# A change to a kernel

A Trainium2 kernel in raw Bass. Each change is traced through the code before it is run; then its result is given, and at the end why.

## The inputs

From the reference program:

~~~python
D_MODEL = 1024
BATCH = 1
SEQ = 512
DEPTH = 2
N_A = DEPTH // 2
N_B = DEPTH - N_A
HEAD_DIM = 64
MEM_LEN = 256
N_MEM_HEADS = 4
MEM_WIDTH = N_MEM_HEADS * HEAD_DIM
MIX_WIDTH = D_MODEL - MEM_WIDTH
CONV_CH = MIX_WIDTH
CONV_WIDTH = 31
N_FOX_HEADS = MIX_WIDTH // HEAD_DIM
D_FF = 2816
FFN_CONV_WIDTH = 3
BLOCK_Q = 128
RMS_EPS = 1e-6
LN_EPS = 1e-5
GRID_W = 64
CHUNK = 128
Q_BLOCK = 128
D_A = D_MODEL // 2
H_A = 8
HD_A = D_A // H_A
D_B = D_MODEL // 2
H_B = D_B // HEAD_DIM
KV_HEADS = 2
Q_PER_KV = H_B // KV_HEADS
D_KV = KV_HEADS * HEAD_DIM
ROPE_AXIS_DIM = HEAD_DIM // 2
ROPE_THETA = 10000.0
EPS = 1e-6
SPLITS = (D_A, D_A, D_A, D_B, D_KV, D_KV, D_B)
D_IN = sum(SPLITS)
D_MIX = D_A + D_B
_drawn_inputs = setup_inputs
def setup_inputs(seed=0):
    out = dict(first_inputs(seed))
    for name, value in second_inputs(seed + 1).items():
        if name != "x":
            out[name + "_2"] = value
    return out
def setup_inputs(seed=0):
    import zlib
    import numpy as np
    out = dict(_drawn_inputs(seed))
    spreads = {}
    factors = {'ln_b': 2.724, 'g_mem': 6.029, 'ln_a_b_2': 3.948, 'q_norm_g_2': 8.0, 'k_norm_g_2': 8.0}
    for name, (base, spread) in spreads.items():
        noise = np.random.default_rng([zlib.crc32(name.encode()), seed]).standard_normal(out[name].shape)
        drawn = base * np.exp(spread * noise) if base else spread * noise
        out[name] = __import__('jax').numpy.asarray(drawn.astype(out[name].dtype))
    for name, factor in factors.items():
        out[name] = (out[name] * factor).astype(out[name].dtype)
    return out
~~~

## The kernel

This version passes the check below. Parts that the changes do not touch are left out, as marked.

~~~python
from contextlib import ExitStack
import concourse.bass as bass
from concourse import mybir
P = 128
T = 512
TM = 256
D = 1024
KT = D // P
HD = 64
MIX = 768
MT = MIX // P
CW = 31
# ... lines 13 to 21 left out
UNIT = KT * P
SLOTS = 4
LINE = 256
AHEAD = SLOTS - 1
# ... lines 26 to 38 left out
U_QM0 = U_MEM0 + 4
U_GLU = U_QM0 + 2
# ... lines 41 to 45 left out
QM_UNIT, Q_UNIT, F_UNIT = 0, 2, 2 + MT
K_UNIT = (9, 10, 12, 14, 16, 18)
V_UNIT = (11, 13, 15, 17, 19, 20)
B_UNITS = F_UNIT + 1 + 2 * MT
U_OUT1 = U_B + B_UNITS
U_UP1 = U_OUT1 + KT
U_DN1 = U_UP1 + UP_UNITS
U_IN2 = U_DN1 + DOWN_UNITS
# ... lines 54 to 60 stand in the diff
L2_UNITS = IN2_UNITS + KT
UNITS = U_IN2 + 2 * L2_UNITS
def accs_before(u):
    n = u
    for first in (U_DN0, U_DN1):
        inside = min(max(u - first, 0), DOWN_UNITS)
        n -= inside - inside // DOWN_PER_TILE
    return n
# ... lines 69 to 76 stand in the diff
                    ("qn0", 1), ("qn1", 1), ("kn0", 1), ("kn1", 1)):
        PARAMS[name] = at
# ... lines 79 to 84 stand in the diff
        self.sem, self.engine, self.n, self.at = sem, engine, 0, 0
    def did(self, ins):
        self.n += 1
        ins.then_inc(self.sem, 1)
        return ins
    def wait(self):
        self.engine.wait_ge(self.sem, self.at + self.n)
    def link(self, ins):
        self.did(ins)
        self.wait()
def two_blocks(nc, wstream, xT, memT, params, consts, rope, wsT, sbT, post_rows, out):
# ... lines 96 to 100 left out
    MUL, ADD, SUB = ALU.mult, ALU.add, ALU.subtract
    ctx = ExitStack()
    with ctx:
        start = (nc.sbuf_base + 31) // 32 * 32
        cursor = [start]
        def put(name, shape, dt, at=None):
# ... lines 107 to 110 left out
            where = cursor[0] if at is None else at
# ... lines 112 to 116 left out
        xs_hi = put("xs_hi", [P, KT, T], f32r)
        xs_lo = put("xs_lo", [P, KT, T], f32r)
        raw = [put(f"raw{s}", [P, UNIT], f32) for s in range(SLOTS)]
        w_hi = [put(f"w_hi{s}", [P, KT, P], f32r) for s in range(SLOTS)]
        w_lo = [put(f"w_lo{s}", [P, KT, P], f32r) for s in range(SLOTS)]
# ... lines 122 to 143 left out
        par = put("par", [P, N_PARAMS], f32)
        g_in = put("g_in", [P, KT], f32)
# ... lines 146 to 172 left out
        def col(name, k=0):
            return par[:, PARAMS[name] + k:PARAMS[name] + k + 1]
# ... lines 175 to 182 left out
        glu = take("glu", [P, MT, T + CW - 1])
# ... lines 184 to 188 left out
        mem_kv0 = take("mem_kv0", [P, 4, TM])
# ... lines 190 to 193 left out
        sqm_sum = take("sqm_sum", [P, TM])
        rstd_m = take("rstd_m", [P, TM])
        gate = [take(f"gate{i}", [P, T]) for i in range(2)]
# ... lines 197 to 226 left out
        banks = ctx.enter_context(nc.psum_tensor("banks", [P, 8, T], f32))
        two_banks = [banks[:, 2 * i:2 * i + 2, :] for i in range(4)]
        bank = [two_banks[i // 2][:, i % 2, :] for i in range(8)]
# ... lines 230 to 234 left out
        b_mix = bank[7]
# ... lines 236 to 242 left out
        def turned_head(k):
            return bank[2 + k % HEAD_BANKS][:, 0:HEAD]
# ... lines 245 to 247 left out
        b_first = bank[2:6]
        b_second = [bank[6], bank[7], bank[0], bank[1]]
        g_post = qk[:, 0:2, :]
        def x_tokens(q, c):
            return x[:, QT * c:QT * c + QT, q * P:(q + 1) * P]
        def w_rows(w, slot, half):
            return w[slot][:].rearrange("p k c -> p (k c)")[:, half * T:(half + 1) * T]
# ... lines 255 to 260 stand in the diff
        first_summed = sem("first_summed")
        ln_rows_up = sem("ln_rows_up")
        ln_rows_down = sem("ln_rows_down")
        x_in = [sem(f"x_in{i}") for i in range(4)]
        mem_in = [sem("mem_in0"), sem("mem_in1")]
        l2_in = sem("l2_in")
        unit_in = [sem(f"unit_in{s}") for s in range(SLOTS)]
        unit_hi = sem("unit_hi")
        unit_lo = sem("unit_lo")
        unit_used = sem("unit_used")
        acc_free = sem("acc_free")
        consts_b = sem("consts_b")
        g_in_ok = sem("g_in_ok")
        split_hi = sem("split_hi")
# ... lines 275 to 280 left out
        cast_down = sem("cast_down")
        x_new = sem("x_new")
        sum_up = sem("sum_up")
        dve_did = sem("dve_did")
# ... lines 285 to 298 left out
        vt_up = sem("vt_up")
# ... lines 300 to 331 left out
        xs_free = sem("xs_free")
# ... lines 333 to 343 left out
        def attention(name, heads, causal, q_of, k_of, v_of, pt, keys, gates, tile0, read, banks=tight):
# ... lines 345 to 359 left out
        def mem_attention(name, qm, kv, vm, pt, read, banks=tight):
# ... lines 361 to 365 left out
        (SP_A, SP_YA, SP_F0, SP_Q, SP_KV, SP_YF, SP_F1, SP_C0, SP_YC0, SP_C1, SP_C1_LAST, SP_YC1) = range(12)
        XF_A, XF_O0, XF_Q, XF_KV, XF_O1, XF_C = range(6)
        att_m0 = mem_attention("m0", qm0, mem_kv0, vm0, [pt0], lambda p: (o_down, p + 1), spaced)
# ... lines 369 to 408 left out
            count += tiles if name not in ("mem", "x", "ln") else 0
# ... lines 410 to 413 left out
        cast_no = {}
        count = 0
        for name in STATS:
            cast_no[name] = count
            count += 5 if name[:2] == "qk" else 1
        QK_ORDER = (4, 0, 1, 2, 3)
        def cast_bank(name, nth=0):
            if name[:2] == "qk":
                return bank[6 - nth % 2]
            return b_mix if name in ("ln0", "ln1") else bank[5] if name == "pre0" else bank[6]
        def x_parts(l, q, c):
            return 2 * QT * l + 2 * q + c + 1
        VT_M0, VT_M1, VT_F, VT_C0, VT_C1, VT_END = 0, 2, 4, 4 + MT, 5 + MT, 6 + MT
# ... lines 427 to 444 stand in the diff
            for u in range(groups * SLOTS, UNITS):
                sp.wait_ge(unit_lo, u - SLOTS + 1)
                sp.dma_start(raw[u % SLOTS][:], wstream[u]).then_inc(unit_in[u % SLOTS], 16)
            for q in range(QT):
                for c in range(2):
                    sp.wait_ge(x_new, x_parts(1, q, c))
                    sp.dma_start(out[:, q, c], o_sb(2 * q + c)).then_inc(out_done, 16)
            sp.wait_ge(out_done, 16 * KT)
        @block.gpsimd
        def _(pool):
            def low(s, u):
                pool.wait_ge(unit_hi, u + 1)
                nc.gpsimd.tensor_tensor(w_lo[s][:].rearrange("p k c -> p (k c)"), raw[s][:],
                                        w_hi[s][:].rearrange("p k c -> p (k c)").bitcast(f32),
                                        SUB).then_inc(unit_lo, 1)
# ... lines 460 to 470 left out
            def lows(first, end):
                n = (end - first) // SLOTS
                if n >= 2:
                    with pool.Fori(0, n) as g:
                        for j in range(SLOTS):
                            low((first + j) % SLOTS, g * SLOTS + first + j)
                    first += n * SLOTS
                for u in range(first, end):
                    low(u % SLOTS, u)
            def diagonals(t):
                if t >= 2:
                    pool.wait_ge(part_up, NQ * (t - 1))
                n, w0 = PE_TAPS[t], PARAMS["w_dw_a"] + t * CW + DVE_TAPS[t]
# ... lines 484 to 496 stand in the diff
                    for i in a_steps(j, k):
                        if i < att_m0.n:
                            scale_block(att_m0, i)
                if 6 <= j < 10:
                    diagonals(j - 4)
            lows(U_MEM1 + AHEAD, U_B + AHEAD)
            for j in range(B_UNITS):
                low((U_B + j + AHEAD) % SLOTS, U_B + j + AHEAD)
# ... lines 505 to 507 left out
            lows(U_OUT1 + AHEAD, U_IN2 + ATT_FIRST + AHEAD)
# ... lines 509 to 517 left out
        def _(act):
            A = nc.scalar.activation
            own = Tally(act_did, act)
            def high(u, g=0):
                s = u % SLOTS
                if u >= SLOTS:
                    act.wait_ge(unit_used, g * SLOTS + (u - SLOTS + 1))
                act.wait_ge(unit_in[s], g * 16 + (u // SLOTS + 1) * 16)
                A(w_hi[s][:].rearrange("p k c -> p (k c)"), raw[s][:], ACT.Copy).then_inc(unit_hi, 1)
# ... lines 527 to 530 left out
            def split(no, gain, source, ready=None):
                for k in range(KT):
# ... lines 533 to 535 left out
                    A(xs_hi[:, k, :], source(k), ACT.Copy, **kw).then_inc(split_hi, 1)
# ... lines 537 to 577 left out
            def odd_down(a, i):
# ... lines 579 to 583 left out
                A(pt_of(a, p)[1][:, 0:nt, qt * P:(qt + 1) * P], a.t[1][:, 0:nt * P].rearrange("p (k q) -> p k q", q=P),
                  ACT.Copy).then_inc(at_pt_odd, 1)
            def out_high(a):
                def hook(p):
                    act.wait_ge(at_o, 2 * (a.p0 + p) + 2)
                    A(xs_hi[:, a.tile0 + p, :], a.o[(a.p0 + p) % len(a.o)][:], ACT.Copy).then_inc(split_hi, 1)
                return hook
            def values_down(no, dst, src_bank):
                act.wait_ge(vt_up, no + 1)
                A(dst, src_bank, ACT.Copy).then_inc(vt_down, 1)
            def ffn(l, up, dn, name):
# ... lines 595 to 597 left out
                with act.Fori(0, FT // 2) as g:
                    for j in range(2):
# ... lines 600 to 604 left out
                        for e, (src, dst) in enumerate(((u_g, t_g), (u_v, t_v))):
                            act.wait_ge(acc_free, g * 4 + (acc0 + 2 * j + e + 1))
# ... lines 607 to 609 left out
                            A(dst[:], src[:, 2:T + 2], ACT.Identity, scale=par[:, bass.ds(ch * 3 + (w0 + 2), 1)],
                              bias=par[:, bass.ds(ch + b0, 1)]).then_inc(tap0, 1)
# ... lines 612 to 614 left out
                        A(hid_hi[:, pair, :], t_g[:], ACT.Copy).then_inc(h_hi, 1)
                for m in range(KT):
                    for c in range(DOWN_PER_TILE):
                        high_for(dn + m * DOWN_PER_TILE + c)
                    act.wait_ge(acc_free, accs_before(dn) + m + 1)
                    if l == 0:
                        square(name, m, x[:, m, :])
                        A(xs_hi[:, m, :], x[:, m, :], ACT.Copy, scale=col("g_mix1", m)).then_inc(split_hi, 1)
                    else:
# ... lines 624 to 654 stand in the diff
                            b_mix[:, 0:TM].rearrange("p (k c) -> p k c", c=P))
            def parts_down(t):
                if t:
                    act.wait_ge(fold_up, NQ * t)
                for i in range(NQ):
                    act.wait_ge(part_up, NQ * t + i + 1)
                    A(part[i][:], b_part[i][:], ACT.Copy).then_inc(part_down, 1)
            def gate_sigmoid(t):
                act.wait_ge(acc_free, U_GLU + 2 * t + 2)
# ... lines 664 to 676 stand in the diff
                        if 1 <= i <= att_m0.n:
                            odd_down(att_m0, i - 1)
            gate_sigmoid(MT - 1)
            high_for(U_MEM1)
            for p in range(2):
                tile_free(XF_A, U_MEM1 - 1, p)
                act.wait_ge(o_down, p + 1)
                A(xs_hi[:, p, :], qm0[:, p, :], ACT.Copy).then_inc(split_hi, 1)
# ... lines 685 to 688 left out
            A(chan_sum[:], bank[2][:], ACT.Copy).then_inc(ln_rows_down, 1)
            for t in range(MT):
                act.wait_ge(s_cent, t + 1)
                A(glu[:, t, 0:T], conv[:, t, :], ACT.Square).then_inc(ln_squared, 1)
# ... lines 693 to 695 left out
            A(rstd_ln[:], bank[4][:], ACT.Copy).then_inc(ln_rows_down, 1)
            high_for(U_OUT0)
            for t in range(MT):
                act.wait_ge(s_norm, t + 1)
                own.link(A(conv[:, t, :], conv[:, t, :], ACT.Silu, scale=col("ln_g", t), bias=col("ln_b", t)))
                if t == 0:
                    act.wait_ge(unit_used, U_MEM1)
                A(xs_hi[:, 2 + t, :], conv[:, t, :], ACT.Copy).then_inc(split_hi, 1)
            residual(U_OUT0, "f0", "g_ffn0", XF_O0)
            ffn(0, U_UP0, U_DN0, "b")
            def kv_high(k):
                tile_free(XF_Q, U_B + F_UNIT - 1, k)
                A(xs_hi[:, k, :], x[:, k, :], ACT.Copy, scale=col("g_kv", k)).then_inc(split_hi, 1)
            def y_high(k):
                tile_free(XF_KV, U_B + B_UNITS - 1, k)
                act.wait_ge(o_down, 2 + k + 1)
                src = qm1[:, k, :] if k < 2 else qf[:, k - 2, :]
                A(xs_hi[:, k, :], src, ACT.Copy).then_inc(split_hi, 1)
            def y_high_late(p):
                act.wait_ge(at_o, 2 * (att_f.p0 + p) + 2)
                tile_free(XF_KV, U_B + B_UNITS - 1, 2 + p)
                A(xs_hi[:, 2 + p, :], att_f.o[0][:], ACT.Copy).then_inc(split_hi, 1)
            for j in range(B_UNITS):
# ... lines 719 to 722 left out
                if j == F_UNIT + 1:
                    act.wait_ge(acc_free, accs_before(U_B) + F_UNIT + 1)
# ... lines 725 to 753 left out
            for l in range(2):
# ... lines 755 to 760 left out
                if l == 1:
                    squares_of_x(2)
                    for k in range(KT):
# ... lines 764 to 766 left out
                        A(xs_hi[:, k, HEAD:T], turned_last(k), ACT.Copy,
                          scale=col("pre_g1", k)).then_inc(split_hi, 1)
                    squares_of_x(3)
                a = att_g[l]
                no = (SP_YC0, SP_YC1)[l]
# ... lines 772 to 795 left out
                for j in range(3, IN2_UNITS):
# ... lines 797 to 834 left out
                    for t in range(3) if j == 3 else (j - 1,) if j <= 5 else ():
                        A(sq_qk[:, t, :], qk[:, t, :], ACT.Square).then_inc(q_sq, 1)
                        A(qk[:, t, :], qk[:, t, :], ACT.Copy,
                          scale=col(f"qn{l}" if t < 4 else f"kn{l}")).then_inc(q_gain, 1)
# ... lines 839 to 877 left out
                if l == 0:
                    for k in range(KT):
                        act.wait_ge(turned, QT - 1 + max(k - HEAD_BANKS + 1, 0))
                        A(xs_hi[:, k, 0:HEAD], turned_head(k), ACT.Copy,
                          scale=col("pre_g1", k)).then_inc(split_hi, 1)
# ... lines 883 to 885 left out
        def _(dve):
            V = nc.vector
            own = Tally(dve_did, dve)
# ... lines 889 to 891 left out
            def scaled(dst, u, width=T, by=None, factor=None, bank=None):
                src = take_acc(u, accs_before(u))
                if bank is not None:
                    src = bank
                by = rstd if by is None else by
                p = dst.shape[0]
                if factor is None:
                    V.tensor_tensor(dst, src[0:p, 0:width], by[0:p, 0:width], MUL).then_inc(acc_free, 1)
                else:
                    V.scalar_tensor_tensor(out=dst, in0=src[0:p, 0:width], scalar=factor, in1=by[0:p, 0:width],
                                           op0=MUL, op1=MUL).then_inc(acc_free, 1)
# ... lines 903 to 908 left out
            def add_square(name, k):
                base = norm_at[name][1]
                dve.wait_ge(squared, base + k + 1)
                src = (sq_va if name in ("ln0", "ln1") else sq)[(base + k) % 2][:]
# ... lines 913 to 920 left out
            def invert(name):
                n = stat_no[name]
                if name[:2] == "qk":
                    w, channels, eps = 40, HD, EPS_2
                else:
                    w = QT
                    _, _, channels, eps = NORMS[norm_at[name][0]]
                if name == "mem":
                    w = 2
                if name == "fin":
                    w = 2 * QT
                if name == "pre1":
                    dve.wait_ge(x_ss_ok, QT)
                else:
                    dve.wait_ge(stat_up, up_no[name] + 1)
                if n:
                    dve.wait_ge(cast_up, cast_no[name])
                m, t = (b_mix[:, TM + 64 * i:TM + 64 * i + w] for i in range(2))
                r = small[:, 0:w]
                sums = b_mix[:, 0:w] if name != "pre1" else x_ss[:]
                if name == "ln":
                    channels *= Q
                own.link(V.tensor_scalar(m, sums, 1.0 / channels, eps, MUL, ADD))
                if name == "fin":
                    own.link(V.tensor_scalar(r[:, 0:QT], m[:, 0:QT], EPS_2, None, MUL))
                    own.link(V.scalar_tensor_tensor(out=m[:, QT:w], in0=sums[:, QT:w], scalar=1.0 / channels,
                                                    in1=r[:, 0:QT], op0=MUL, op1=ADD))
                own.link(V.tensor_scalar(t.bitcast(i32), m.bitcast(i32), 1, None, ALU.arith_shift_right))
                own.link(V.tensor_scalar(r.bitcast(i32), t.bitcast(i32), -1.0, ROOT_BITS, MUL, ADD))
                for step in range(3):
                    own.link(V.tensor_tensor(t, m, r, MUL))
                    own.link(V.scalar_tensor_tensor(out=t, in0=t, scalar=-0.5, in1=r, op0=MUL, op1=MUL))
                    ins = V.scalar_tensor_tensor(out=r, in0=t, scalar=1.5, in1=r, op0=ADD, op1=MUL)
                    if step < 2:
                        own.link(ins)
                ins.then_inc(stat_inv, 1)
# ... lines 957 to 960 left out
            def low(no, gain, k):
                dve.wait_ge(split_hi, KT * no + k + 1)
                V.scalar_tensor_tensor(out=xs_lo[:, k, :], in0=x[:, k, :], scalar=col(gain, k),
                                       in1=xs_hi[:, k, :].bitcast(f32), op0=MUL, op1=SUB).then_inc(split_lo, 1)
            def residual(first, name, no, gain):
                for m in range(KT):
# ... lines 967 to 970 left out
                    src = take_acc(u, accs_before(u))
                    if u in (U_OUT0, U_OUT0 + 1):
                        src = bank[2 + m]
# ... lines 974 to 1022 left out
            def ffn(l, up, dn, name):
# ... lines 1024 to 1029 left out
                def pair_down(g, j, banks):
                    pair = g * 2 + j
                    n = g * 2 + (pairs0 + j)
                    for e, dst in enumerate((u_g, u_v)):
                        dve.wait_ge(unit_used, g * 4 + (up + 2 * j + e + 1))
                        V.tensor_tensor(dst[:, 2:T + 2], banks[e], rstd[:], MUL).then_inc(acc_free, 1)
# ... lines 1036 to 1049 left out
                    V.tensor_tensor(hid_lo[:, pair, :], t_g[:], hid_hi[:, pair, :].bitcast(f32),
                                    SUB).then_inc(h_lo, 1)
# ... lines 1052 to 1057 left out
                for m in range(KT):
                    dve.wait_ge(unit_used, dn + (m + 1) * DOWN_PER_TILE)
                    V.tensor_tensor(x[:, m, :], x[:, m, :], acc[(accs_before(dn) + m) % 2][:],
                                    ADD).then_inc(acc_free, 1)
# ... lines 1062 to 1064 left out
                    else:
                        add_square(name, 2 * m)
                        add_square(name, 2 * m + 1)
                        dve.wait_ge(split_hi, KT * SP_C0 + m + 1)
                        V.scalar_tensor_tensor(out=xs_lo[:, m, :], in0=x[:, m, :], scalar=g_in[:, m:m + 1],
                                               in1=xs_hi[:, m, :].bitcast(f32), op0=MUL, op1=SUB).then_inc(split_lo, 1)
            def layer_norm(name, base, src, n, total=b_vt[1], copies=1):
                dve.wait_ge(sum_up, base[0] + 1)
                for t in range(n):
                    V.scalar_tensor_tensor(out=src[:, t, :], in0=total[:], scalar=-1.0 / (n * P * copies), in1=src[:, t, :],
                                           op0=MUL, op1=ADD).then_inc(s_cent, 1)
            def partial_sum(dst, src, n):
                own.link(V.tensor_tensor(dst[:], src[:, 0, :], src[:, 1, :], ADD))
                for t in range(2, n):
                    if t < n - 1:
# ... lines 1080 to 1115 stand in the diff
                V.scalar_tensor_tensor(out=conv[:, t, :], in0=b_fold[:], scalar=col("b_dw_a", t), in1=conv[:, t, :],
                                       op0=ADD, op1=ADD).then_inc(conv_down, 1)
            def glu_product(t):
                dve.wait_ge(gate_ok, t + 1)
                V.scalar_tensor_tensor(out=glu[:, t, CW - 1:], in0=glu[:, t, CW - 1:], scalar=col("b_glu", t),
                                       in1=gate[t % 2][:], op0=ADD, op1=MUL).then_inc(glu_ok, 1)
                dve.wait_ge(glu_ok, t + 1)
            def conv_taps(t, first, end):
                even = {0: bank[7], 1: bank[7], 3: bank[2], 4: bank[2]}.get(t, chain[0])
                for tap in range(first, min(end, DVE_TAPS[t])):
# ... lines 1126 to 1129 left out
                    else:
                        dve.wait_ge(dve_did, own.n - 1)
                        own.did(V.scalar_tensor_tensor(out=c, in0=window, scalar=weight, in1=c, op0=MUL, op1=ADD))
                    if tap == DVE_TAPS[t] - 1:
                        own.wait()
                        own.link(V.tensor_tensor(conv[:, t, :], even[:], chain[1][:], ADD))
            def mem_out_down(p):
                dve.wait_ge(at_o, 2 * p + 2)
                V.tensor_copy(qm0[:, p, :], att_m0.o[0][:]).then_inc(o_down, 1)
            for j in range(2 * MT):
                t = j // 2 - 1
                if j >= 2 and j % 2 == 0:
                    own.wait()
                    glu_product(t)
                for k in range(KT):
                    at = KT * (j % 2) + k
                    for i in a_steps(j, k):
                        if i < att_m0.n:
                            maxima(att_m0, i)
                        if 1 <= i <= att_m0.n:
                            even_down(att_m0, i - 1)
                        if i < att_m0.n:
                            inverses(att_m0, i)
                        p = pair_ended(i)
                        if p is not None:
                            mem_out_down(p)
                    if t >= 0:
# ... lines 1157 to 1163 stand in the diff
            conv_finish(MT - 2)
            conv_finish(MT - 1)
            layer_norm("ln", (0,), conv, MT, bank[2], Q)
            for p in range(2):
                dve.wait_ge(split_hi, KT * SP_YA + p + 1)
                V.tensor_tensor(xs_lo[:, p, :], qm0[:, p, :], xs_hi[:, p, :].bitcast(f32), SUB).then_inc(split_lo, 1)
            for j in range(4):
                mem_down(mem_kv1, j, U_MEM1, acc[j // 2])
            invert("ln")
            spread("ln", rstd)
            for t in range(MT + 2):
                if t < MT:
                    V.tensor_tensor(conv[:, t, :], conv[:, t, :], rstd[:], MUL).then_inc(s_norm, 1)
                if t >= 2:
                    dve.wait_ge(split_hi, KT * SP_YA + t + 1)
                    V.tensor_tensor(xs_lo[:, t, :], conv[:, t - 2, :], xs_hi[:, t, :].bitcast(f32),
                                    SUB).then_inc(split_lo, 1)
# ... lines 1181 to 1186 left out
            def kv_low(k):
                dve.wait_ge(split_hi, KT * SP_KV + k + 1)
                V.scalar_tensor_tensor(out=xs_lo[:, k, :], in0=x[:, k, :], scalar=col("g_kv", k),
                                       in1=xs_hi[:, k, :].bitcast(f32), op0=MUL, op1=SUB).then_inc(split_lo, 1)
            def gate_sums():
                dve.wait_ge(f_act, 3)
                own.link(V.tensor_scalar(fl[2][:], fl[0][:], col("b_f"), 0.0, ADD, ALU.min))
# ... lines 1194 to 1197 left out
                for low in (slice(P // 4, P // 2), slice(3 * P // 4, P)):
                    V.tensor_tensor(gates[low, :], fl[3][low, :], gates[low, :].bitcast(f32), SUB).then_inc(f_done, 1)
# ... lines 1200 to 1203 left out
            def y_low(k):
                dve.wait_ge(split_hi, KT * SP_YF + k + 1)
                src = qm1[:, k, :] if k < 2 else qf[:, k - 2, :] if k < KT - 2 else att_f.o[0][:]
                V.tensor_tensor(xs_lo[:, k, :], src, xs_hi[:, k, :].bitcast(f32), SUB).then_inc(split_lo, 1)
# ... lines 1208 to 1250 left out
            def final_norm():
                dve.wait_ge(cast_up, cast_no["pre0"] + 1)
                for k in range(KT):
                    ins = V.scalar_tensor_tensor(out=x[:, k, :], in0=x[:, k, :], scalar=col("g_final", k),
                                                 in1=cast_bank("pre0")[:], op0=MUL, op1=MUL)
                ins.then_inc(cast_down, 1)
            for l in range(2):
# ... lines 1258 to 1264 left out
                no = (SP_YC0, SP_YC1)[l]
# ... lines 1266 to 1404 left out
        def _(pe):
# ... lines 1406 to 1410 left out
            def unit(u, a, hi=xs_hi, lo=xs_lo, width=T, first=None, hook=None, g=0, first_sem=None, lead=0,
                     before=(), freed=None, wait_acc=True,
                     dst=None):
                slot = u % SLOTS
                pe.wait_ge(unit_lo, g * SLOTS + (u + 1))
                if a >= 2 and wait_acc:
                    pe.wait_ge(acc_free, g * SLOTS + (a - 1))
                for k in range(KT):
                    for at, step in before:
                        if at == k:
                            step()
                    if first is not None:
                        pe.wait_ge(split_lo if first_sem is None else first_sem, first + min(k + lead, KT - 1) + 1)
                    last = products((acc[a % 2] if dst is None else dst)[:, 0:width], slot, k, hi[:, k, :], lo[:, k, :], k == 0, k == KT - 1)
                    if freed is not None and k < KT - 1:
                        last.then_inc(freed, 1)
                    if hook is not None and k in hook:
                        hook[k]()
                last.then_inc(unit_used, 1)
# ... lines 1430 to 1486 left out
            def part_unit(u, dst, first, columns, end, before=()):
# ... lines 1488 to 1494 left out
                if end:
                    last.then_inc(unit_used, 1)
            def enter_second(u, a):
# ... lines 1498 to 1500 left out
                for e in range(2):
                    pe.wait_ge(unit_lo, u + e + 1)
                    pe.wait_ge(acc_free, a - 1 + e)
# ... lines 1504 to 1507 left out
                pe.wait_ge(unit_lo, u + 3)
# ... lines 1509 to 1513 left out
            def enter_first(u, a):
                unit(u, a, first=KT * SP_C0, hook={KT - 1: lambda: stat("fin")})
                unit(u + 1, a + 1, hook={KT - 1: lambda: cast("fin", at=QT)})
                unit(u + 2, a + 2, hook={3: lambda: cast("pre0")}, wait_acc=False, dst=b_s[2])
            def stat(name, src=sq_sum, tiles=QT):
                if name in ("mem", "x"):
                    pe.wait_ge(first_summed, 1 if name == "mem" else 2)
                else:
                    _, base = norm_at[name]
                    count = NORMS[norm_at[name][0]][1]
                    pe.wait_ge(sq_added, base + count)
                n = stat_no[name]
                if n:
                    pe.wait_ge(stat_inv, n)
                for q in range(tiles):
                    last = MM(b_mix[:, q:q + 1], src[:, q * P:(q + 1) * P], ones[:, 0:1], start=True, stop=True)
                if name == "fin":
                    for q in range(tiles):
                        last = MM(b_mix[:, QT + q:QT + q + 1], sq_sum_fin[:, q * P:(q + 1) * P], ones[:, 0:1],
                                  start=True, stop=True)
                last.then_inc(stat_up, 1)
            def cast(name, tiles=QT, at=0):
                c = cast_no[name]
                pe.wait_ge(stat_inv, stat_no[name] + 1)
                if c:
                    pe.wait_ge(cast_down, c)
                for q in range(tiles):
                    last = nc.tensor.transpose(cast_bank(name)[:, q * P:(q + 1) * P],
                                               small[:, at + q:at + q + 1].to_broadcast([P, P]), ident)
                last.then_inc(cast_up, 1)
            def values_up(no, src, parts):
                if no:
                    pe.wait_ge(vt_down, no)
                b = bank[4] if no >= VT_C0 else b_mix
                for q in range(parts):
                    last = nc.tensor.transpose(b[:, q * P:(q + 1) * P], src[:, q * P:(q + 1) * P], ident)
                last.then_inc(vt_up, 1)
            def scores(a, i):
                b = a.i0 + i
                p, qt = i // QT, i % QT
                nk = keys_of(a, qt)
                if b >= len(a.s):
                    pe.wait_ge(at_exp, 2 * (b + 1 - len(a.s)))
# ... lines 1557 to 1578 left out
            def output(a, p):
                n = a.p0 + p
                pe.wait_ge(at_pt_even, a.i0 + QT * (p + 1))
                pe.wait_ge(at_pt_odd, a.i0 + QT * (p + 1))
                n1 = n - len(a.o)
                if n1 >= 0:
                    b = [c for c in attentions if c.p0 <= n1][-1]
                    s, v = b.read(n1 - b.p0)
                    pe.wait_ge(s, v)
                nt = a.keys // P
                for k in range(nt):
                    q0 = k * P if a.causal else 0
                    for e in range(2):
                        last = MM(a.o[n % len(a.o)][half(e), q0:T], a.v_of(2 * p + e, k), pt_of(a, p)[e][:, k, q0:T],
                                  start=(k == 0), stop=(k == nt - 1))
                        if k == nt - 1:
                            last.then_inc(at_o, 1)
# ... lines 1596 to 1605 left out
            def ffn(l, up, dn, name, no):
# ... lines 1607 to 1615 left out
                with pe.Fori(0, 2) as g:
                    for m in range(4):
                        pe.wait_ge(acc_free, g * 4 + (a0 + m - 1))
                        for c in range(DOWN_PER_TILE):
# ... lines 1620 to 1622 left out
                            pe.wait_ge(unit_lo, g * (4 * DOWN_PER_TILE) + (u + 1))
# ... lines 1624 to 1628 left out
                            last.then_inc(unit_used, 1)
# ... lines 1630 to 1650 left out
            def mem_unit(u, dst, first=None, before=()):
                pe.wait_ge(unit_lo, u + 1)
                for k in range(KT):
# ... lines 1654 to 1658 left out
                    last = products(dst, u % SLOTS, k, mem_hi[:, k, :], mem_lo[:, k, :], k == 0, k == KT - 1)
                last.then_inc(unit_used, 1)
            def half_bank(b, j):
                return b[:, j % 2 * TM:j % 2 * TM + TM]
            def a_step(i):
                if i < att_m0.n:
                    if i == 0:
                        pe.wait_ge(acc_free, U_GLU)
                    scores(att_m0, i)
                p = pair_ended(i)
                if p is not None:
                    pe.wait_ge(vt_down, VT_M0 + 2)
                    output(att_m0, p)
                if 1 <= i <= att_m0.n:
                    transposes(att_m0, i - 1)
            def ln_rows(dst, src, tiles):
                for t in tiles:
                    rows = slice(Q * (t % NQ), Q * (t % NQ) + Q)
                    last = MM(dst[rows, :], ones[:, 0:Q], src(t), start=t < NQ, stop=t + NQ >= MT)
                return last
            def ln_sums(first, end):
                pe.wait_ge(conv_down, end)
                return ln_rows(bank[2], lambda t: conv[:, t, :], range(first, end))
            def ln_total():
                pe.wait_ge(ln_rows_down, 1)
                MM(bank[2][:], ones, chan_sum[:], start=True, stop=True).then_inc(sum_up, 1)
# ... lines 1685 to 1687 left out
            def ln_stat():
                pe.wait_ge(ln_rows_down, 2)
                pe.wait_ge(stat_inv, stat_no["ln"])
                for q in range(QT):
                    last = MM(b_mix[:, q:q + 1], rstd_ln[:, q * P:(q + 1) * P], ones[:, 0:1], start=True, stop=True)
                last.then_inc(stat_up, 1)
            OUT0_BANK = (bank[2], bank[3], acc[0], acc[1])
            def out0_part(m, first, end):
                u = U_OUT0 + m
                if first == 0:
                    pe.wait_ge(unit_lo, u + 1)
                for k in range(first, end):
                    pe.wait_ge(split_lo, KT * SP_YA + k + 1)
# ... lines 1701 to 1723 stand in the diff
                    pe.wait_ge(at_pt_even, att_m0.n)
                    pe.wait_ge(at_pt_odd, att_m0.n)
                    pe.wait_ge(o_down, 2)
                if 6 <= j < 11:
                    conv_parts(j - 6)
            pe.wait_ge(acc_free, U_MEM1)
            mem_unit(U_MEM1, half_bank(acc[0], 0))
            conv_parts(MT - 1)
            ln_sums(0, MT - 1)
            mem_unit(U_MEM1 + 1, half_bank(acc[0], 1))
# ... lines 1734 to 1741 left out
            pe.wait_ge(acc_free, U_OUT0)
# ... lines 1743 to 1750 left out
            def b_step(i):
                if i < B_BLOCKS:
                    a, n = b_block(i)
                    if a is att_m1 and n == 0:
                        pe.wait_ge(acc_free, accs_before(U_B) + Q_UNIT)
# ... lines 1756 to 1758 left out
                    if a is att_f and n % QT == 0:
                        pe.wait_ge(acc_free, accs_before(U_B) + K_UNIT[n // QT] + 1)
# ... lines 1761 to 1766 left out
            def b_output(a, p):
                pe.wait_ge(vt_down, VT_M1 + 2 if a is att_m1 else VT_F + p + 1)
                output(a, p)
            def fox_values(t):
                pe.wait_ge(acc_free, accs_before(U_B) + V_UNIT[t] + 1)
                values_up(VT_F + t, vst[t % 2], QT)
            for j in range(B_UNITS):
                before = [(k, lambda i=i: b_step(i)) for k in range(KT) for i in b_steps(j, k)]
                if j - 1 in V_UNIT[:MT - 1]:
                    before.append((3, lambda: fox_values(V_UNIT.index(j - 1))))
                unit(U_B + j, accs_before(U_B) + j,
                     first=KT * SP_Q if j == 0 else KT * SP_KV if j == F_UNIT else None,
                     hook={3: lambda: stat("b")} if j == 0 else {3: lambda: cast("b")} if j == 1 else None,
                     before=before, freed=xs_free if j in (F_UNIT - 1, B_UNITS - 1) else None)
# ... lines 1781 to 1788 left out
            for l in range(2):
# ... lines 1790 to 1810 left out
                HEADS_AT = {
# ... lines 1812 to 1877 left out
                for j in range(3, IN2_UNITS):
                    before = [(k, lambda i=i: attention_step(i)) for k, i in steps_in(j)] + HEADS_AT.get(j, [])
# ... lines 1880 to 1975 left out
    put("b_f", np.tile(np.concatenate([a["b_f"], np.zeros(P // 4 - N_FOX, np.float32)]), 4))
# ... lines 1977 to 2026 left out
~~~

## The check

Each version is built for the chip and then run in the instruction-level simulator with its race detector on. The run must end, and the outputs must be finite and agree with the reference within bounds. A version can fail by a data race, a semaphore race, a deadlock, NaN or inf, wrong values, a read of memory that it has not written, or a refusal by the build. The simulator fills memory that was never written with NaN and refuses most reads of bytes that still belong to an earlier tile.

## Change 1, to the kernel above

~~~diff
--- before.py
+++ after.py
@@ -54,7 +54,7 @@
 IN2_UNITS = DFF // P
 ATT_FIRST = 9
 STEP = 6
-A_AT = [divmod(12 + 43 * i // 9, KT) for i in range(10)]
+A_AT = [divmod(16 + 39 * i // 9, KT) for i in range(10)]
 B_AT = [(3 + i, 4) for i in range(8)]
 B_AT += [divmod(11 * KT + 40 * p // 3 + q, KT) for p in range(MT) for q in (0, 3, 6, 10)]
 B_LATE = 7
@@ -69,8 +69,8 @@
 PARAMS = {}
 def _place_params():
     at = 0
-    for name, n in (("g_mix0", KT), ("g_mix1", KT), ("b_glu", 2 * MT), ("w_dw_a", MT * CW), ("b_dw_a", MT),
-                    ("ln_g", MT), ("ln_b", MT), ("g_kv", KT), ("b_f", 1), ("g_mem", KT), ("g_ffn0", KT),
+    for name, n in (("g_mem", KT), ("g_mix0", KT), ("g_mix1", KT), ("b_glu", 2 * MT), ("w_dw_a", MT * CW),
+                    ("b_dw_a", MT), ("ln_g", MT), ("ln_b", MT), ("g_kv", KT), ("b_f", 1), ("g_ffn0", KT),
                     ("g_ffn1", KT), ("w_dw_f0", 2 * FT * 3), ("w_dw_f1", 2 * FT * 3), ("b_dw_f0", 2 * FT),
                     ("b_dw_f1", 2 * FT), ("g_final", KT), ("pre_g0", KT), ("pre_g1", KT), ("post_g0", KT),
                     ("post_g1", KT), ("lna_g0", AT), ("lna_g1", AT), ("lna_b0", AT), ("lna_b1", AT),
@@ -79,6 +79,7 @@
         at += n
     return at
 N_PARAMS = _place_params()
+FIRST_PARAMS = 2 * KT
 N_CONSTS = 4 * P + 2 + N_FOX + Q
 class Tally:
     def __init__(self, sem, engine):
@@ -255,6 +256,7 @@
         def sem(name):
             return ctx.enter_context(nc.semaphore(name))
         consts_in = sem("consts_in")
+        gains_in = sem("gains_in")
         params_in = sem("params_in")
         ln_squared = sem("ln_squared")
         first_squared = sem("first_squared")
@@ -427,18 +429,30 @@
         block = ctx.enter_context(nc.Block())
         @block.sync
         def _(sp):
-            sp.dma_start(raw[0][:], wstream[0]).then_inc(unit_in[0], 16)
-            sp.dma_start(par[:], params).then_inc(params_in, 16)
+            def weights(u):
+                if u >= SLOTS:
+                    sp.wait_ge(unit_lo, u - SLOTS + 1)
+                sp.dma_start(raw[u % SLOTS][:], wstream[u]).then_inc(unit_in[u % SLOTS], 16)
+            def x_tiles(i):
+                sp.dma_start(x[:, 2 * i:2 * i + 2, :], xT[:, 2 * i:2 * i + 2, :]).then_inc(x_in[i], 16)
+            weights(0)
+            sp.dma_start(par[:, 0:FIRST_PARAMS], params[:, 0:FIRST_PARAMS]).then_inc(gains_in, 16)
             for i in range(2):
                 sp.dma_start(memx[:, 4 * i:4 * i + 4, :], memT[:, 4 * i:4 * i + 4, :]).then_inc(mem_in[i], 16)
-            sp.dma_start(raw[1][:], wstream[1]).then_inc(unit_in[1], 16)
+            weights(1)
+            weights(2)
+            x_tiles(0)
+            weights(3)
+            x_tiles(1)
+            weights(4)
+            x_tiles(2)
+            x_tiles(3)
+            sp.dma_start(par[:, FIRST_PARAMS:], params[:, FIRST_PARAMS:]).then_inc(params_in, 16)
             sp.dma_start(cst[:], consts).then_inc(consts_in, 16)
-            for i in range(4):
-                sp.dma_start(x[:, 2 * i:2 * i + 2, :], xT[:, 2 * i:2 * i + 2, :]).then_inc(x_in[i], 16)
-                if i < 2:
-                    sp.dma_start(raw[2 + i][:], wstream[2 + i]).then_inc(unit_in[2 + i], 16)
+            for u in range(SLOTS + 1, 2 * SLOTS):
+                weights(u)
             groups = UNITS // SLOTS
-            with sp.Fori(1, groups) as g:
+            with sp.Fori(2, groups) as g:
                 for s in range(SLOTS):
                     sp.wait_ge(unit_lo, g * SLOTS + s - SLOTS + 1)
                     sp.dma_start(raw[s][:], wstream[g * SLOTS + s]).then_inc(unit_in[s], 16)
@@ -484,13 +498,17 @@
                 nc.gpsimd.tensor_tensor(diag[t % 2][:, 0:n, :], fold.unsqueeze(1).to_broadcast([P, n, Q]),
                                         par[:, w0:w0 + n].unsqueeze(2).to_broadcast([P, n, Q]),
                                         MUL).then_inc(diag_ok, 1)
-            for u in range(U_GLU + AHEAD):
-                low(u % SLOTS, u)
-                if u == 4:
-                    pool.wait_ge(params_in, 16)
-                    pool.wait_ge(consts_in, 16)
-                if u in (4, 5):
-                    diagonals(u - 4)
+            low(0, 0)
+            pool.wait_ge(unit_lo, 3)
+            low(3, 3)
+            low(0, 4)
+            pool.wait_ge(unit_lo, 6)
+            low(2, 6)
+            pool.wait_ge(params_in, 16)
+            pool.wait_ge(consts_in, 16)
+            for t in range(2):
+                diagonals(t)
+                low((7 + t) % SLOTS, 7 + t)
             for j in range(2 * MT):
                 low((U_GLU + j + AHEAD) % SLOTS, U_GLU + j + AHEAD)
                 for k in range(KT):
@@ -624,31 +642,36 @@
                         square(name, 2 * m, x[:, m, :])
                         square(name, 2 * m + 1, x[:, m, :], scale=col("g_final", m))
                         A(xs_hi[:, m, :], x[:, m, :], ACT.Copy, scale=g_in[:, m:m + 1]).then_inc(split_hi, 1)
+            def x_high(k):
+                if k % 2 == 0:
+                    act.wait_ge(x_in[k // 2], 16)
+                A(xs_hi[:, k, :], x[:, k, :], ACT.Copy, scale=col("g_mix0", k)).then_inc(split_hi, 1)
             high(0)
-            act.wait_ge(params_in, 16)
+            act.wait_ge(gains_in, 16)
             for k in range(KT):
                 if k % 4 == 0:
                     act.wait_ge(mem_in[k // 4], 16)
                 A(mem_hi[:, k, :], memx[:, k, :], ACT.Copy, scale=col("g_mem", k)).then_inc(memsplit_hi, 1)
-                if k == 3:
-                    high(1)
+            high(1)
             high(2)
             for k in range(KT):
                 A(mem_sq[:, k, :], memx[:, k, :], ACT.Square).then_inc(first_squared, 1)
+                if k == 3:
+                    high(3)
             for k in range(KT):
-                if k % 2 == 0:
-                    act.wait_ge(x_in[k // 2], 16)
-                A(xs_hi[:, k, :], x[:, k, :], ACT.Copy, scale=col("g_mix0", k)).then_inc(split_hi, 1)
+                x_high(k)
+                if k == 1:
+                    high(4)
+            high(5)
+            for k in range(KT):
                 A(x_sq[:, k, :], x[:, k, :], ACT.Square).then_inc(first_squared, 1)
-                if k == 1:
-                    high(3)
-            high(4)
-            high(5)
+            high(6)
+            act.wait_ge(params_in, 16)
             act.wait_ge(consts_in, 16)
             A(ident_b[:], ident, ACT.Copy).then_inc(consts_b, 1)
             A(mask_b[:], mask, ACT.Copy).then_inc(consts_b, 1)
             A(sel[:], gate_of, ACT.Copy).then_inc(consts_b, 1)
-            for u in range(6, U_GLU + AHEAD):
+            for u in range(7, U_GLU + AHEAD):
                 high(u)
             def mem_values_down(t):
                 values_down(VT_M0 + t, vm0[:, :, t * P:(t + 1) * P],
@@ -664,13 +687,15 @@
                 A(gate[t % 2][:], gate[t % 2][:], ACT.Sigmoid, bias=col("b_glu", MT + t)).then_inc(gate_ok, 1)
             for j in range(2 * MT):
                 high_for(U_GLU + j)
-                if j < 2:
-                    mem_values_down(j)
+                if j == 2:
+                    mem_values_down(0)
                 if j >= 2 and j % 2 == 0:
                     gate_sigmoid(j // 2 - 1)
                 if 7 <= j < 12:
                     parts_down(j - 7)
                 for k in range(KT):
+                    if (j, k) == (2, 2):
+                        mem_values_down(1)
                     for i in a_steps(j, k):
                         if i < att_m0.n:
                             exponentials(att_m0, i)
@@ -1080,36 +1105,45 @@
                         own.link(V.tensor_tensor(dst[:], dst[:], src[:, t, :], ADD))
                     else:
                         V.tensor_tensor(dst[:], dst[:], src[:, t, :], ADD).then_inc(s_sum, 1)
-            dve.wait_ge(params_in, 16)
-            V.tensor_tensor(g_in[:], par[:, PARAMS["g_final"]:PARAMS["g_final"] + KT],
-                            par[:, PARAMS["pre_g0"]:PARAMS["pre_g0"] + KT], MUL).then_inc(g_in_ok, 1)
+            def weight_low(u):
+                dve.wait_ge(unit_hi, u + 1)
+                dve.wait_ge(unit_lo, u)
+                V.tensor_tensor(w_lo[u % SLOTS][:].rearrange("p k c -> p (k c)"), raw[u % SLOTS][:],
+                                w_hi[u % SLOTS][:].rearrange("p k c -> p (k c)").bitcast(f32),
+                                SUB).then_inc(unit_lo, 1)
+            def mem_down(dst, j, first, src):
+                dve.wait_ge(unit_used, first + j // 2 * 2 + 2)
+                V.tensor_tensor(dst[:, j, :], src[:, j % 2 * TM:j % 2 * TM + TM], rstd_m[:], MUL).then_inc(acc_free, 1)
+            dve.wait_ge(gains_in, 16)
             for k in range(KT):
                 dve.wait_ge(memsplit_hi, k + 1)
                 V.scalar_tensor_tensor(out=mem_lo[:, k, :], in0=memx[:, k, :], scalar=col("g_mem", k),
                                        in1=mem_hi[:, k, :].bitcast(f32), op0=MUL, op1=SUB).then_inc(memsplit_lo, 1)
+            weight_low(1)
+            weight_low(2)
             dve.wait_ge(first_squared, KT)
             V.tensor_reduce(sqm_sum[:], mem_sq[:].rearrange("p k t -> p t k"), AX.X, ADD).then_inc(first_summed, 1)
             for k in range(KT):
                 dve.wait_ge(split_hi, KT * SP_A + k + 1)
                 V.scalar_tensor_tensor(out=xs_lo[:, k, :], in0=x[:, k, :], scalar=col("g_mix0", k),
                                        in1=xs_hi[:, k, :].bitcast(f32), op0=MUL, op1=SUB).then_inc(split_lo, 1)
-                if k == 5:
-                    invert("mem")
+            weight_low(5)
+            invert("mem")
             dve.wait_ge(first_squared, 2 * KT)
             V.tensor_reduce(sq_sum[:], x_sq[:].rearrange("p k t -> p t k"), AX.X, ADD).then_inc(first_summed, 1)
             spread("mem", rstd_m, TM)
-            def mem_down(dst, j, first, src):
-                dve.wait_ge(unit_used, first + j // 2 * 2 + 2)
-                V.tensor_tensor(dst[:, j, :], src[:, j % 2 * TM:j % 2 * TM + TM], rstd_m[:], MUL).then_inc(acc_free, 1)
             for j in range(4):
                 mem_down(mem_kv0, j, U_MEM0, bank[4 + j // 2])
-            dve.wait_ge(first_summed, 2)
-            for t in range(MT):
-                own.did(V.memset(glu[:, t, 0:CW - 1], 0.0))
             invert("x")
             spread("x", rstd)
             for j in range(2):
                 scaled(qm0[:, j, :], U_QM0 + j, factor=HD ** -0.5, bank=bank[2 + j])
+            dve.wait_ge(params_in, 16)
+            V.tensor_tensor(g_in[:], par[:, PARAMS["g_final"]:PARAMS["g_final"] + KT],
+                            par[:, PARAMS["pre_g0"]:PARAMS["pre_g0"] + KT], MUL).then_inc(g_in_ok, 1)
+            dve.wait_ge(first_summed, 2)
+            for t in range(MT):
+                own.did(V.memset(glu[:, t, 0:CW - 1], 0.0))
             def conv_finish(t):
                 dve.wait_ge(fold_up, NQ * (t + 1))
                 own.wait()
@@ -1157,7 +1191,8 @@
                         conv_taps(t, at, at + 1)
                 if 8 <= j < 12:
                     conv_finish(j - 8)
-                scaled(glu[:, j // 2, CW - 1:] if j % 2 == 0 else gate[j // 2 % 2][:], U_GLU + j)
+                scaled(glu[:, j // 2, CW - 1:] if j % 2 == 0 else gate[j // 2 % 2][:], U_GLU + j,
+                       bank=bank[6] if j == 2 else None)
             glu_product(MT - 1)
             own.wait()
             conv_taps(MT - 1, 0, DVE_TAPS[MT - 1])
@@ -1701,23 +1736,27 @@
                     last = products(OUT0_BANK[m][:], u % SLOTS, k, xs_hi[:, k, :], xs_lo[:, k, :], k == 0, k == KT - 1)
                 if end == KT:
                     last.then_inc(unit_used, 1)
+            def first_stat(name, *where):
+                pe.wait_ge(consts_in, 16)
+                stat(name, *where)
             for j in range(4):
                 mem_unit(U_MEM0 + j, half_bank(bank[4 + j // 2], j), first=0 if j == 0 else None)
-                if j == 2:
-                    pe.wait_ge(consts_in, 16)
-                    stat("mem", sqm_sum, 2)
-                if j == 3:
-                    cast("mem", 2)
-            unit(U_QM0, U_QM0, first=KT * SP_A, wait_acc=False, dst=bank[2])
-            unit(U_QM0 + 1, U_QM0 + 1, before=[(2, lambda: stat("x"))], wait_acc=False, dst=bank[3])
+            unit(U_QM0, U_QM0, first=KT * SP_A, before=[(1, lambda: first_stat("mem", sqm_sum, 2))], wait_acc=False,
+                 dst=bank[2])
+            unit(U_QM0 + 1, U_QM0 + 1, before=[(5, lambda: cast("mem", 2))], wait_acc=False, dst=bank[3])
             for j in range(2 * MT):
                 before = [(k, lambda i=i: a_step(i)) for k in range(KT) for i in a_steps(j, k)]
                 if j == 0:
-                    before.append((4, lambda: cast("x")))
-                unit(U_GLU + j, U_GLU + j, before=before, freed=xs_free if j == 2 * MT - 1 else None, wait_acc=j >= 2)
-                if j < 2:
-                    pe.wait_ge(acc_free, U_QM0)
-                    values_up(VT_M0 + j, mem_kv0[:, 2 + j, :], 2)
+                    before.append((7, lambda: stat("x")))
+                if j == 1:
+                    before.append((5, lambda: cast("x")))
+                if j == 2:
+                    pe.wait_ge(cast_down, cast_no["x"] + 1)
+                    before.append((2, lambda: values_up(VT_M0 + 1, mem_kv0[:, 3, :], 2)))
+                unit(U_GLU + j, U_GLU + j, before=before, freed=xs_free if j == 2 * MT - 1 else None, wait_acc=j >= 3,
+                     dst=bank[6] if j == 2 else None)
+                if j == 1:
+                    values_up(VT_M0, mem_kv0[:, 2, :], 2)
                 if 7 <= j < 12:
                     conv_fold(j - 7)
                 if j == 6:
~~~

### Trace

**1. Hunks in order.**
- `A_AT` starts at 16 instead of 12. The ten attention steps sit at 16, 20, 24, 29, 33, 37, 42, 46, 50 and 55.
- `PARAMS` puts `g_mem` first, and `FIRST_PARAMS = 16`.
- A new semaphore, `gains_in`, is added.
- SP loads `par` in two pieces and interleaves weights with x. Its `Fori` starts at 2.
- Pool keeps `low` for units 0, 3, 4, 6, 7 and 8. Units 1, 2 and 5 go to DVE as `weight_low`.
- ACT reorders its prologue. `mem_values_down(0)` moves to j=2 and `mem_values_down(1)` to (j, k) = (2, 2).
- DVE moves `g_in`, the memsets and `invert("mem")`. At j=2 it scales from `bank[6]`.
- PE moves the mem/x `stat` and `cast` calls. `values_up` moves to the end of j=1 and to k=2 of j=2. Unit j=2 goes to `bank[6]`, and `wait_acc` becomes `j >= 3`.

**2. Parameters.** Columns 0 to 15 hold `g_mem` and `g_mix0`. Before `params_in`, ACT uses only `col("g_mem")` and `col("g_mix0")`. DVE uses the same two, and `g_in` now comes after its own `dve.wait_ge(params_in, 16)`. Pool waits `params_in` and `consts_in` before `diagonals`. The two DMA pieces are disjoint. The visible host line writes by name (`put("b_f", ...)`); the other host lines are left out.

**3. Can `unit_lo`, now raised by two engines, be met by the wrong increment?** `U_QM0 = U_MEM0 + 4` and `U_GLU = U_QM0 + 2`; with U_MEM0 = 0 these are 4 and 6.
- Pool takes the count to 1.
- `weight_low(1)` waits 1 and gives 2. `weight_low(2)` waits 2 and gives 3.
- Pool waits 3, and units 3 and 4 give 5.
- `weight_low(5)` waits 5 and gives 6.
- Pool waits 6, and unit 6 gives 7.

Every hand-over is a full wait, so value n always means units 0 to n-1. This closes.

**4. Slot reuse.** `low(0, 4)` overwrites `w_lo[0]` after `unit_hi` reaches 5, and `high(4)` waited `unit_used` 1. `weight_low(5)` has `unit_hi` 6 behind it, and `high(5)` waited `unit_used` 2. `weights(4)` waits `unit_lo` 1. The first loop trip, g=2, s=0, waits 8-4+1 = 5, which is right for unit 8. A `tensor_tensor` over SBUF inputs is legal on DVE.

**5. Is there a cycle in the prologue?**
- SP's wait for `unit_lo` 1 needs only DMA 0, `high(0)` and `low(0, 0)`.
- `high(5)` needs `unit_used` 2, which PE reaches after units 0 and 1.
- `high(6)` needs unit 2, whose low half DVE makes before any x work.
- Unit 4 holds `first_stat` at k=1, which needs `first_summed` 1. DVE raises that before its x loop.
- `weight_low(5)` precedes `invert("mem")`, so unit 5 can start and reach `cast("mem")` at k=5.
- `stat("x")` at (0, 7) needs `first_summed` 2 and the first `stat_inv`. `cast("x")` at (1, 5) follows `invert("x")`.

No cycle appears.

**6. PE no longer waits `acc_free` before the first `values_up`. Is `mem_kv0[:, 2, :]` written by then?** `cast("x")` at (1, 5) waits `stat_inv` 2. DVE raises that in `invert("x")`, issued after all four `mem_down` calls. The Trainium skill's tensor engine page calls DVE's queue strict FIFO, and the semaphore rides on a later instruction's completion. `invert`'s use of `b_mix` is covered by the same wait.

**7. Bank 6 at j=2.** `cast("x")` wrote `bank[6]`, and `spread("x")` evacuates it. PE's `pe.wait_ge(cast_down, cast_no["x"] + 1)` covers that read if `spread` raises `cast_down`, in lines left out. Whether `spaced` score banks include bank 6 is also in lines left out; nothing is concluded from it.

**8. Bank 7 at j=2. Who else uses it while `values_up(VT_M0 + 1, ...)` runs there?** `b_mix = bank[7]`. In `values_up`, no=1 is below `VT_C0`, so the transposes write `b_mix[:, 0:256]`. ACT reads `b_mix[:, 0:TM]` in `mem_values_down(1)`.

On DVE at j=2, t = 0. `conv_taps` sets `even = {0: bank[7], 1: bank[7], ...}`. At k=0, `at` = 0, so `conv_taps(0, 0, 1)` runs tap 0. The tap body's first lines are left out, but the closing line adds `even[:]` and `chain[1][:]` over a whole `conv[:, t, :]`. `even` is therefore a 512-column accumulator filling bank 7 during j=2 and j=3.

**9. What ordered these in the version before?** Both `values_up` calls followed units j=0 and j=1, and ACT read them with `if j < 2: mem_values_down(j)`. At j=2 ACT then issued `gate_sigmoid(0)`, raising `gate_ok` 1. DVE's `glu_product(0)` waits `gate_ok` 1 before any tap. Both value copies were thus complete before tap 0 touched bank 7.

**10. Does that chain hold now?** ACT at j=2 runs `high_for(8)`, `mem_values_down(0)`, then `gate_sigmoid(0)`. Only at k=2 does it run `mem_values_down(1)`. So `gate_ok` 1 covers value copy 0 and not copy 1.

Other candidates for an order:
- DVE's `maxima(att_m0, 0)` at (2, 0) depends on the scores PE issued at (2, 0), ahead of `values_up` at (2, 2).
- `even_down(att_m0, 0)` at (2, 4) depends on PE transposes issued after `values_up`, but DVE has already issued taps 0 to 3 by then.
- In the other direction, `values_up` waits only `vt_down` 1, which says nothing of DVE's taps.
- Within `conv_taps`, the printed waits are on `dve_did`, DVE's own count.

No printed line orders tap 0 against the PE write or the ACT read.

**11. Consequence.** DVE writes bank 7 with tap 0 and later updates it with further even taps. Around the same time PE writes columns 0 to 255 and ACT reads them. Either the conv partial sum or the value tile can be overwritten. The PSUM page says two engines on one bank and quadrant raise `PSUM_COLLISION` and must be guarded by semaphores.

**12. Remaining places.** The memsets of `glu` still follow `first_summed` 2 and precede `own.wait()` at j=2. At j=3, `wait_acc` with a=9 waits `acc_free` 8, which frees `acc[1]` from unit 7. Unit 10 then waits 9, past `acc[0]`'s last reader.

**13. Weighing.** The `unit_lo` hand-over, slots and prologue order hold. The unordered use of bank 7 at j=2 exists on every schedule, and a race detector meets it before any output could be compared. The forecast is a data race in PSUM between DVE's conv taps and the second value transpose and its copy. What remains in doubt is a possible wait in the unprinted tap lines.

Verdict before the run: it fails with a data race (chance of passing: 7 in 100).

### Result

The version failed with a data race.

~~~text
PsumBankConflict: PSUM bank conflict (core 0): DVE WRITE(banks) and the earlier PE WRITE(banks) both use PSUM bank 7, partitions 0-31, and nothing orders them: the earlier instruction is PE instruction #216 and engine DVE is only synchronized with PE instructions through #208.
Prior Instruction I-5441 :  PE Matmult out=[dt.float32@banks_set+3712:[[4096, 128], [1, 128]]] in=[dt.float32@cst_82_set:[[558, 128], [1, 128]], dt.float32@mem_kv0_103_set+896:[[1024, 128], [1, 128]]] start_tensor_calc=True stop_tensor_calc=True is_transpose=True tile_size=(128, 128) tile_position=(0, 0)  update:S[vt_up]++1
Current Instruction I-2729 : DVE TensorScalarPtr out=[dt.float32@banks_set+3584:[[4096, 128], [1, 512]]] in=[dt.float32@glu_98_set:[[3252, 128], [1, 512]], dt.float32@par_83_set+36:[[677, 128], [1, 1]]] op0=AluOpType.mult reverse0=False op1=AluOpType.bypass reverse1=False apply_transpose=False is_tensor_scalar_addr=False is_scalar_tensor_tensor=False is_tensor_tensor_scan=False negate_second_output=False  update:S[dve_did]++1
~~~

## Trying a fix

Step 10 found this fault. The PE write is the second value transpose into bank 7, raising `vt_up`. The DVE write is tap 0 for t = 0, covering 512 columns and ordered only through PE #208, before #216. Tap 0 needs a wait for `vt_down` 2.

~~~diff
--- before.py
+++ after.py
@@ -1188,4 +1188,6 @@
                         if p is not None:
                             mem_out_down(p)
+                    if (j, k) == (2, 0):
+                        dve.wait_ge(vt_down, VT_M0 + 2)
                     if t >= 0:
                         conv_taps(t, at, at + 1)
~~~

`vt_down` 2 follows ACT's read, which follows the PE transposes, so tap 0 comes after both. The wait stands behind DVE's attention work at (2, 0), so ACT can pass `exponentials(att_m0, 0)` and reach (2, 2); PE needs only unit 8's weights to get there. No cycle is visible. The main risk is another conflict that the first one hid, such as bank 6 against the left-out `spaced` banks. Chance of passing: 82 in 100.

The patched version passed the check.

The run confirms that DVE's wait for `vt_down` 2 orders tap 0 after the transposes and ACT's copy; it did not run on a chip. It cures the fault. It holds tap 0 until that copy is done, which the shared bank requires. Copying both tiles before `gate_sigmoid(0)`, with `values_up` earlier too, is another place. The forecast's "PE needs only unit 8's weights" is false: PE also waits `cast_down`, `acc_free` 6 in `a_step(0)` and, in `values_up`, `vt_down` 1.

## Why change 1 failed

The deciding rule comes from the Trainium skill's PSUM page: accesses by two engines to one bank and quadrant must be ordered by semaphores. Before the change, ACT copied both tiles at `j < 2`, ahead of `gate_sigmoid(0)`, so `gate_ok` 1 covered them. The page reports collisions with wrong data on a chip, and here columns 128 to 255 overlap outright, so a chip can be harmed (not run).

The trace in hindsight. Steps 8 to 10 decided it, and they hold. Recounted: the `A_AT` positions, the `unit_lo` hand-over 1, 2, 3, 5, 6, 7, the first `Fori` wait 5, and `acc_free` 8 freeing unit 7. The first result settles step 13's doubt about the unprinted tap lines.

Step 7 rested on the left-out `spread` and drew no conclusion about the `spaced` banks; the patched version leaves both as they were and passed. Step 6 inferred completion order from a strict FIFO queue, and the patched version passed with no direct `acc_free` wait there. Step 2 saw the host layout in one line only.

To carry over. When a producer and its copy out of PSUM are moved, list every other user of that bank. Check that the semaphore which used to imply the copy was done is still raised after it, or that another wait orders the two, as the patch's wait for `vt_down` 2 does.
